# A change to a kernel

A Trainium2 kernel in raw Bass. Each change is traced through the code before it is run; then its result is given, and at the end why.

## The inputs

From the reference program:

~~~python
D_MODEL = 1024
BATCH = 1
SEQ = 128
DEPTH = 2
DEC_BATCH = 1
DEC_SEQ = 256
PAST_LEN = 128
GRID_W = 64
ROPE_BASE = 10000.0
N_HEADS = 8
N_KV_HEADS = 2
GROUPS = N_HEADS // N_KV_HEADS
HEAD_DIM = 64
WINDOW = 128
BLOCK = 128
Q_DIM = N_HEADS * HEAD_DIM
KV_DIM = N_KV_HEADS * HEAD_DIM
POOL_SIZES = (2, 4, 8, 16)
N_POOL_GROUPS = len(POOL_SIZES)
POOL_DIM = D_MODEL // 2
POOL_GROUP_DIM = POOL_DIM // N_POOL_GROUPS
IN_DIM = Q_DIM + 2 * KV_DIM + POOL_DIM
MIX_OUT = Q_DIM + POOL_DIM
CONV_DIM = D_MODEL
CONV_WIDTH = 31
N_KEYS = 128
N_EXPERTS = N_KEYS * N_KEYS
PEER_HEADS = 8
PEER_QDIM = 256
PEER_HALF = PEER_QDIM // 2
PEER_TOPK = 16
PEER_CHUNK = 128
N_ATTN_LAYERS = (DEPTH + 1) // 2
N_CONV_LAYERS = DEPTH // 2
EPS = 1e-6
NEG = -1e30
kernel_name = "hybrid_prefix_diffusion_step"
_drawn_inputs = setup_inputs
def setup_inputs(seed: int = 0) -> dict:
    key = jax.random.key(seed)
    ks = iter(jax.random.split(key, 40))
    nrm = lambda shape, s=1.0: jax.random.normal(next(ks), shape, jnp.float32) * s
    D = D_MODEL
    L, LA, LC = DEPTH, N_ATTN_LAYERS, N_CONV_LAYERS
    return {
        'x_prompt': nrm((BATCH, SEQ, D)),
        'x_sample': nrm((DEC_BATCH, DEC_SEQ, D)),
        'c': nrm((DEC_BATCH, D)),
        'cache_k': nrm((DEC_BATCH, LA, PAST_LEN, N_KV_HEADS, HEAD_DIM)),
        'cache_v': nrm((DEC_BATCH, LA, PAST_LEN, N_KV_HEADS, HEAD_DIM)),
        'c_ctx': nrm((D,)),
        'mod_w': nrm((L, D, 6 * D), 0.5 * D ** -0.5),
        'mod_b': nrm((L, 6 * D), 0.02),
        'norm_mix_g': 1.0 + nrm((L, D), 0.1),
        'norm_ffn_g': 1.0 + nrm((L, D), 0.1),
        'w_in': nrm((LA, D, IN_DIM), D ** -0.5),
        'attn_sink': nrm((LA, N_HEADS)),
        'w_pool': nrm((LA, N_POOL_GROUPS, POOL_GROUP_DIM, POOL_GROUP_DIM), POOL_GROUP_DIM ** -0.5),
        'pool_scale': 1.0 + nrm((LA, POOL_DIM), 0.1),
        'w_out': nrm((LA, MIX_OUT, D), MIX_OUT ** -0.5),
        'conv_w1': nrm((LC, D, 2 * CONV_DIM), D ** -0.5),
        'conv_b1': nrm((LC, 2 * CONV_DIM), 0.02),
        'conv_dw': nrm((LC, CONV_WIDTH, CONV_DIM), CONV_WIDTH ** -0.5),
        'conv_dw_b': nrm((LC, CONV_DIM), 0.02),
        'conv_ln_g': 1.0 + nrm((LC, CONV_DIM), 0.1),
        'conv_ln_b': nrm((LC, CONV_DIM), 0.02),
        'conv_w2': nrm((LC, CONV_DIM, D), CONV_DIM ** -0.5),
        'conv_b2': nrm((LC, D), 0.02),
        'peer_wq': nrm((L, D, PEER_HEADS * PEER_QDIM), D ** -0.5),
        'peer_keys': nrm((L, PEER_HEADS, 2, N_KEYS, PEER_HALF), PEER_HALF ** -0.5),
        'peer_u': nrm((L, N_EXPERTS, D), D ** -0.5),
        'peer_v': nrm((L, N_EXPERTS, D), 1.0),
        'final_norm_g': 1.0 + nrm((D,), 0.1),
    }
def setup_inputs(seed=0):
    import zlib
    import numpy as np
    out = dict(_drawn_inputs(seed))
    spreads = {}
    factors = {'attn_sink': 6.1,
     'conv_b1': 4.651,
     'conv_dw_b': 3.775,
     'conv_ln_b': 4.989,
     'conv_b2': 3.75}
    for name, (base, spread) in spreads.items():
        noise = np.random.default_rng([zlib.crc32(name.encode()), seed]).standard_normal(out[name].shape)
        drawn = base * np.exp(spread * noise) if base else spread * noise
        out[name] = __import__('jax').numpy.asarray(drawn.astype(out[name].dtype))
    for name, factor in factors.items():
        out[name] = (out[name] * factor).astype(out[name].dtype)
    return out
~~~

## The kernel

This version passes the check below. Parts that the changes do not touch are left out, as marked.

~~~python
from contextlib import ExitStack
import concourse.bass as bass
from concourse import mybir
import numpy as np
ALU = mybir.AluOpType
ACT = mybir.ActivationFunctionType
AX = mybir.AxisListType
F32 = mybir.dt.float32
F32R = mybir.dt.float32r
BF16 = mybir.dt.bfloat16
U32 = mybir.dt.uint32
P = 128
D = 1024
KC = D // P
CTX = 128
LAT = 256
T = CTX + LAT
NT = T // P
# ... lines 19 to 21 left out
GRID_W = 64
HEAD_DIM = 64
N_HEADS = 8
PAIRS = N_HEADS // 2
SCALE = HEAD_DIM ** -0.5
WINDOW = 128
PAST = 128
POOL_SIZES = (2, 4, 8, 16)
NG = len(POOL_SIZES)
PAD = max(POOL_SIZES) // 2
POOL_W = PAD + CTX + PAD + LAT + PAD
CONV_WIDTH = 31
CPAD = CONV_WIDTH // 2
CONV_IN = CPAD + CTX + CPAD + LAT + CPAD
CONV_OUT = CONV_IN - 2 * CPAD
CONV_DVE = 6
N_KEYS = 128
PEER_HEADS = 8
HS = 2 * PEER_HEADS
TOPK = 16
LOWEST = -3.0e38
TOK = 4
# ... lines 44 to 50 stand in the diff
SETS = CHUNK // TOK
WORK = 16600
RING = 4
LEAD = 2
MOD_BLOCKS = DEPTH * 6 * KC
MSLOTS = 4
# ... lines 57 to 61 left out
M0, R0 = {}, {}
_m = _r = 0
for _name, _count in SEGMENTS:
    M0[_name], R0[_name] = _m, _r
# ... lines 66 to 71 stand in the diff
        return
    engine.wait_ge(semaphore, count)
def rounds(engine, count, body, peel=False):
# ... lines 75 to 78 left out
def constants():
# ... lines 80 to 82 left out
    rows = (t // GRID_W).astype(np.float32)[None, :] * freqs[:, None]
    cols = (t % GRID_W).astype(np.float32)[None, :] * freqs[:, None]
    ang = np.concatenate([rows, rows, cols, cols, rows, rows, cols, cols], 0).astype(np.float32)
    turn = np.zeros((P, P), np.float32)
# ... lines 87 to 95 left out
    inv = np.zeros((P, NG, T), np.float32)
# ... lines 97 to 105 left out
def build(nc, io):
    ctx = ExitStack()
    with ctx:
        def sb(name, shape, dt=F32):
            return ctx.enter_context(nc.sbuf_tensor(name, shape, dt))
        def sem(name):
            return ctx.enter_context(nc.semaphore(name))
        x = sb("x", [P, KC, T])
        hf = sb("hf", [P, KC, T])
        h_hi = sb("h_hi", [P, KC, T], F32R)
        h_lo = sb("h_lo", [P, KC, T], F32R)
        raw = sb("raw", [P, RING, D])
        w_hi = sb("w_hi", [P, RING, D], F32R)
        w_lo = sb("w_lo", [P, RING, D], F32R)
# ... lines 120 to 129 left out
        sink = sb("sink", [P, N_HEADS])
        pool_scale = sb("pool_scale", [P, NG])
# ... lines 132 to 135 left out
        turn = sb("turn", [P, P])
# ... lines 137 to 139 left out
        iota16 = sb("iota16", [P, TOPK])
        stat = sb("stat", [P, 4, CONV_OUT])
        work = sb("work", [P, WORK])
        ps = ctx.enter_context(nc.psum_tensor("ps", [P, 8, 512], F32))
        PROJ = 0
        ACC = 2
# ... lines 146 to 152 left out
        def region(*shape, at=None):
            if at is not None:
                place[0] = at
            n = int(np.prod(shape))
            v = work[:, place[0]:place[0] + n]
            place[0] += n
            assert place[0] <= WORK, place[0]
            names = "abcd"[:len(shape)]
            return v if len(shape) == 1 else v.rearrange(
                f"p ({' '.join(names)}) -> p {' '.join(names)}", **dict(zip(names, shape)))
# ... lines 163 to 165 left out
        inv = region(NG, T)
        w_pool = region(NG, P)
        cache_k = region(PAST)
        cache_v = region(P)
        qk = region(5, T)
        turned = region(5, LAT)
        v_nat = region(NT, P)
        u_pad = region(NG, POOL_W)
# ... lines 174 to 180 stand in the diff
        conv = region(KC, CONV_OUT)
        conv_sq = region(KC, CONV_OUT)
        glu = region(2, 2, T)
        odd = region(2, CONV_OUT)
        stage = region(2, N_KEYS, CHUNK, at=0)
# ... lines 186 to 195 stand in the diff
        col_key = region(2, T)
# ... lines 197 to 204 stand in the diff
        small_loaded = sem("small_loaded")
        keys_loaded = sem("keys_loaded")
        first_loaded = sem("first_loaded")
        c_loaded = sem("c_loaded")
        mod_raw = [sem(f"mod_raw{j}") for j in range(MSLOTS)]
        raw_ready = [sem(f"raw_ready{j}") for j in range(RING)]
# ... lines 211 to 218 left out
        lo_ready = sem("lo_ready")
        block_done = sem("block_done")
        proj_taken = sem("proj_taken")
# ... lines 222 to 227 left out
        operand_ready = sem("operand_ready")
        dve_order = sem("dve_order")
        act_order = sem("act_order")
        turn_done = sem("turn_done")
        roped = sem("roped")
        logits_done = sem("logits_done")
        max_ready = sem("max_ready")
        exp_ready = sem("exp_ready")
        logits_read = sem("logits_read")
        p_ready = sem("p_ready")
        pt_done = sem("pt_done")
# ... lines 239 to 246 stand in the diff
        gelu_done = sem("gelu_done")
        a_stored = [sem(f"a_stored{j}") for j in range(4)]
        top_ready = sem("top_ready")
# ... lines 250 to 284 left out
        small = [
            (sink[:, :], io["sink"]), (pool_scale[:, :], io["pool_scale"]),
            (b1[:, :], io["b1"]), (dw[:, :, :], io["dw"]), (cvecs[:, :, :], io["cvecs"]),
            (turn[:, :], io["c_turn"]), (ident[:, :], io["c_ident"]), (cos, io["c_cos"]), (sin, io["c_sin"]),
            (mask, io["c_mask"]), (inv, io["c_inv"]), (w_pool, io["w_pool"]), (cache_k, io["cache_k"]),
            (cache_v, io["cache_v"]),
# ... lines 291 to 293 left out
        def _(sp):
# ... lines 295 to 400 left out
            for k in range(0, KC, 2):
                sp.wait_ge(out_ready, k + 2)
                sp.dma_start(io["y"][:, k:k + 2], hf[:, k:k + 2, :]).then_inc(out_stored, 16)
# ... lines 404 to 406 left out
        def _(pool):
            nc.gpsimd.iota(iota_b[:, :], pattern=[[1, P]], base=0, channel_multiplier=0,
                           allow_small_or_imprecise_dtypes=True).then_inc(iota_ready, 1)
            nc.gpsimd.iota(iota16[:, :], pattern=[[1, TOPK]], base=0, channel_multiplier=0,
                           allow_small_or_imprecise_dtypes=True).then_inc(iota_ready, 1)
            def low(m, j):
# ... lines 413 to 422 stand in the diff
            order = [0]
            def settle(ins):
                order[0] += 1
                ins.then_inc(act_order, 1)
                act.wait_ge(act_order, order[0])
            def high(i, step, m, wait_free=True):
                count = i * (16 * step // RING) + 16 * (m // RING + 1)
                act.wait_ge(raw_ready[m % RING], count)
                if wait_free:
                    act.wait_ge(block_done, i * step + (m - RING + 1))
                nc.scalar.activation(w_hi[:, m % RING, :], raw[:, m % RING, :], ACT.Copy).then_inc(hi_ready, 1)
            def ahead(i, step, m):
                if m + LEAD < BLOCKS:
                    high(i, step, m + LEAD, wait_free=m + LEAD >= RING)
            def projected(i, step, m):
                act.wait_ge(block_done, i * step + (m + 1))
# ... lines 439 to 461 left out
            def high_operand(k):
                nc.scalar.activation(h_hi[:, k, :], hf[:, k, :], ACT.Copy).then_inc(hi_part, 1)
            def gated(name, layer, part):
                m0 = M0[name]
                act.wait_ge(mod_ready, [MOD_EARLY - 2 * KC, MOD_BLOCKS][layer] // MSLOTS)
                with act.Fori(0, 2) as i:
                    for j in range(4):
                        ahead(i, 4, m0 + j)
                        projected(i, 4, m0 + j)
                        for g, start, n in SEGS:
# ... lines 472 to 474 left out
                            last = nc.scalar.activation(
                                hf[:, bass.ds(k, 1), start:start + n],
                                ps[:, PROJ + (R0[name] + j) % 2, start:start + n].unsqueeze(1), ACT.Identity,
                                scale=mod[:, col, g:g + 1].rearrange("p a b -> p (a b)"), bias=bias)
                        last.then_inc(proj_taken, 1)
            def attention():
                act.wait_ge(small_loaded, 16 * len(small))
                for c in range(10):
# ... lines 483 to 486 left out
                    src = ps[:, PROJ + (R0["in"] + c) % 2, :]
                    if c < 5:
                        last = nc.scalar.activation(qk[:, c, :], src[:, 0:T], ACT.Copy)
                    elif c < 9:
                        for g, start, n in SEGS:
                            at = PAD * (g + 1) + start
                            last = nc.scalar.activation(u_pad[:, c - 5, at:at + n], src[:, start:start + n], ACT.Copy)
                    else:
                        last = nc.scalar.activation(v_nat.rearrange("p n d -> p (n d)"), src[:, 0:T], ACT.Copy)
                    last.then_inc(proj_taken, 1)
                act.wait_ge(proj_taken, R0["in"] + 10)
                act.dma_start(io["state_k"], qk[:, 4, 0:CTX]).then_inc(state_out, 16)
# ... lines 499 to 536 stand in the diff
                    for j in range(4):
                        ahead(i, 4, M0["w1"] + j)
                        projected(i, 4, M0["w1"] + j)
                        src = ps[:, PROJ + (R0["w1"] + j) % 2, 0:T]
                        s = j // 2
                        if j % 2 == 0:
                            since(act, glu_out, i * 2)
                            nc.scalar.activation(glu[:, s, 0, :], src, ACT.Sigmoid,
                                                 bias=b1[:, bass.ds(i * 2 + (KC + s), 1)]).then_inc(proj_taken, 1)
                        else:
                            nc.scalar.activation(glu[:, s, 1, :], src, ACT.Identity,
                                                 bias=b1[:, bass.ds(i * 2 + s, 1)]).then_inc(proj_taken, 1)
                rounds(act, 4, gates, peel=True)
                for c in range(KC - CONV_DVE):
                    for j in range(CONV_WIDTH):
# ... lines 552 to 555 left out
                        nc.scalar.activation(diag[:, j, :], ident[:, :], ACT.Copy,
                                             scale=dw[:, CONV_DVE + c, j:j + 1]).then_inc(diag_ready, 1)
# ... lines 558 to 575 left out
            def scores(layer):
# ... lines 577 to 581 left out
                def queries(i):
# ... lines 583 to 589 left out
                    def take(j):
                        act.wait_ge(s_done, i * 4 + (layer * HS + j + 1))
                        nc.scalar.activation(
                            s_all[:, :, bass.ds(i * 4 + j, 1), :].rearrange("p n a k -> p n (a k)"),
                            ps[:, ACC + j, 0:T].rearrange("p (n k) -> p n k", n=NT), ACT.Copy).then_inc(s_taken, 1)
# ... lines 595 to 603 left out
            def gelu(layer, i, step, m, r, count):
# ... lines 605 to 607 left out
                nc.scalar.activation(ga[:, j, :], ps[:, PROJ + r % 2, 0:T], ACT.Gelu).then_inc(proj_taken, 1)
                act.wait_ge(proj_taken, i * step + (r + 1))
                act.dma_start(one(a_dram, i * step + count), ga[:, j, :]).then_inc(a_stored[j], 16)
            def experts(layer):
                m0, r0 = M0[f"u{layer}"], R0[f"u{layer}"]
                def plain(i, first=0, count=4):
                    for j in range(first, first + count):
# ... lines 615 to 621 stand in the diff
                    for j in range(2 * SETS):
                        b = UBLOCKS + j
                        ahead(i, 2 * SETS, m0 + b)
                        gelu(layer, i, 2 * SETS, m0 + b, r0 + b, b)
# ... lines 626 to 630 left out
                        nc.scalar.activation(
                            stage[:, s, :, tok:tok + TOK].rearrange("p k t -> p t k"),
                            ps[:, ACC + j % HOTS, :].rearrange("p (t k) -> p t k", k=N_KEYS), ACT.Copy).then_inc(g_taken, 1)
# ... lines 634 to 666 left out
        def _(dve):
            order = [0]
            def settle(ins):
                order[0] += 1
                ins.then_inc(dve_order, 1)
                dve.wait_ge(dve_order, order[0])
# ... lines 673 to 675 left out
            def broad(ap, shape, *axes):
                for a in axes:
                    ap = ap.unsqueeze(a)
                return ap.broadcast_to(shape)
# ... lines 680 to 745 left out
                def low(k):
                    parts[0] += 1
                    dve.wait_ge(hi_part, parts[0])
                    for g, start, count in SEGS:
                        cols = slice(start, start + count)
                        last = stt(h_lo[:, k, cols], hf[:, k, cols], mod_col(layer, 3 * which, k, g),
                                   h_hi[:, k, cols].bitcast(F32), ALU.add, ALU.subtract)
                    last.then_inc(operand_ready, 1)
                pipelined(scaled, low)
            def low_operand(k):
                parts[0] += 1
                dve.wait_ge(hi_part, parts[0])
                tt(h_lo[:, k, :], hf[:, k, :], h_hi[:, k, :].bitcast(F32), ALU.subtract).then_inc(operand_ready, 1)
            def square(k):
                tt(hf[:, k, :], x[:, k, :], x[:, k, :], ALU.mult).then_inc(sq_ready, 1)
            def residual(name):
                for k in range(KC):
                    dve.wait_ge(proj_taken, R0[name] + k + 1)
                    settle(tt(x[:, k, :], x[:, k, :], hf[:, k, :], ALU.add))
                    square(k)
            def attention():
                with dve.Fori(MOD_FIRST // MSLOTS, (MOD_EARLY - 8) // MSLOTS) as i:
                    mod_four(i)
                dve.wait_ge(small_loaded, 16 * len(small))
                dve.wait_ge(turn_done, 1)
                rot = ps[:, ACC:ACC + 3, :].rearrange("p a b -> p (a b)")[:, 0:5 * LAT].rearrange(
                    "p (c t) -> p c t", c=5)
# ... lines 773 to 793 stand in the diff
                    dve.wait_ge(logits_done, n + 1)
                    if n >= 2:
                        dve.wait_ge(pt_done, n - 1)
                    bank = ACC + 2 * b
                    ts(logits[:, b, 0:CTX], ps[:, bank, 0:CTX], SCALE, None, ALU.mult)
                    stt(logits[:, b, CTX:CTX + T], ps[:, bank, CTX:CTX + T], SCALE, mask[:, 0, :], ALU.mult, ALU.add)
                    stt(logits[:, b, CTX + T:CTX + 2 * T], ps[:, bank + 1, 0:T], SCALE, mask[:, 1, :],
                        ALU.mult, ALU.add).then_inc(logits_read, 1)
                    dve.wait_ge(logits_read, n + 1)
# ... lines 803 to 806 left out
                    ts(sm[:, b, 1, :], sm[:, b, 1, :], -1.0, None, ALU.mult).then_inc(max_ready, 1)
                def back(n):
                    b = n % 2
                    dve.wait_ge(exp_ready, n + 1)
# ... lines 811 to 813 left out
                    for piece, width in enumerate((CTX, T, T)):
                        part = logits[:, b, start:start + width]
                        last = ts(part, part, sm[:, b, 4, piece:piece + 1], None, ALU.mult)
                        start += width
                    last.then_inc(p_ready, 1)
                front(0)
# ... lines 820 to 828 stand in the diff
                mod_scales([1])
                residual("out")
            def convolution():
                def product(i, s):
                    dve.wait_ge(proj_taken, i * 4 + (R0["w1"] + 2 * s + 2))
                    for g, start, n in SEGS:
                        at = CPAD * (g + 1) + start
# ... lines 836 to 838 left out
                def taps(k, first, end):
                    if first == 0:
                        dve.wait_ge(glu_out, k + 1)
                    for j in range(first, end):
                        src = a_pad[:, bass.ds(k, 1), j:j + CONV_OUT]
# ... lines 844 to 872 left out
                for k in range(KC):
                    tt(conv[:, k, :], conv[:, k, :], stat[:, 0, :], ALU.subtract).then_inc(centred, 1)
                dve.wait_ge(mean_done, 2)
                scale_of(ACC + 1, CONV_OUT)
                def scaled(k):
                    tt(conv[:, k, :], conv[:, k, :], stat[:, 2, :], ALU.mult).then_inc(z_ready, 1)
                pipelined(scaled, low_operand)
                residual("w2")
# ... lines 881 to 886 stand in the diff
                    for t, c in each:
                        last = nc.vector.max(vals[:, t, c, 0:8], s_all[:, t, c, :])
# ... lines 889 to 895 left out
                    for t, c in each:
                        last = nc.vector.max(vals[:, t, c, 8:16], s_all[:, t, c, :])
                    settle(last)
# ... lines 899 to 946 stand in the diff
                settle(nc.vector.tensor_reduce(gsum[:, 0, :], e, AX.X, ALU.add))
                settle(nc.vector.reciprocal(gsum[:, 1, :], gsum[:, 0, :]))
                tt(e, e, broad(gsum[:, 1, :], [P, NT * PEER_HEADS, TOPK], 2), ALU.mult).then_inc(sel_ready, 1)
# ... lines 950 to 973 left out
            def sweep(layer):
# ... lines 975 to 1005 left out
                for k in range(KC):
                    if k < KC - 1:
                        dve.wait_ge(y_done, layer * (KC - 1) + k + 1)
                    else:
                        dve.wait_ge(block_done, M0[f"v{layer}"] + N_KEYS)
                    for g, start, n in SEGS:
                        cols = slice(start, start + n)
# ... lines 1013 to 1025 left out
            normalise(2 * DEPTH)
        @block.tensor
        def _(pe):
# ... lines 1029 to 1052 stand in the diff
                    pe.wait_ge(sq_ready, n * KC + k + 1)
# ... lines 1054 to 1081 stand in the diff
                    if n >= 2:
                        pe.wait_ge(logits_read, n - 1)
                    bank = ACC + 2 * (n % 2)
                    mm(ps[:, bank, 0:CTX], qk[rows, c, 0:CTX], qk[rows, 4, 0:CTX], start=True, stop=True)
                    for b in range(2):
                        out = ps[:, bank, CTX:CTX + T] if b == 0 else ps[:, bank + 1, 0:T]
                        q = qk[rows, c, CTX + b * P:CTX + (b + 1) * P]
# ... lines 1089 to 1097 stand in the diff
                    flat = ps[:, 6:8, :].rearrange("p a b -> p (a b)")
                    for s in range(7):
# ... lines 1100 to 1127 stand in the diff
                    k = CONV_DVE + c
                    pe.wait_ge(glu_out, k + 1)
                    for j in range(CONV_WIDTH):
# ... lines 1131 to 1148 left out
            def scores(layer):
                m0, r0 = M0[f"wq{layer}"], R0[f"wq{layer}"]
                pe.wait_ge(keys_loaded, 16 * (layer + 1))
                def queries(i):
                    def score(j):
                        pe.wait_ge(proj_taken, i * 4 + (r0 + j + 1))
                        if j == 0:
                            since(pe, s_taken, i * 4 + layer * HS)
                        for t in range(NT):
                            last = mm(ps[:, ACC + j, t * P:(t + 1) * P], ga[:, j, t * P:(t + 1) * P],
# ... lines 1159 to 1165 stand in the diff
                    score(3)
                rounds(pe, HS // 4, queries, peel=True)
            def experts(layer):
                m0, r0 = M0[f"u{layer}"], R0[f"u{layer}"]
# ... lines 1170 to 1177 stand in the diff
                        last = nc.tensor.transpose(ps[:, ACC + a, t * P:(t + 1) * P], sel[:, s, t, :], ident[:, :])
                last.then_inc(cols_done, 1)
                def with_table(i):
# ... lines 1181 to 1227 left out
        rows, cols = w.shape
# ... lines 1229 to 1231 left out
    heads = [h for c in range(PAIRS) for h in (c, c + PAIRS)]
# ... lines 1233 to 1245 left out
        "sink": np.tile(i["attn_sink"][0][None, :], (P, 1)),
# ... lines 1247 to 1271 left out
    for n, shape in OUTS.items():
# ... lines 1273 to 1280 left out
~~~

## The check

Each version is built for the chip and then run in the instruction-level simulator with its race detector on. The run must end, and the outputs must be finite and agree with the reference within bounds. A version can fail by a data race, a semaphore race, a deadlock, NaN or inf, wrong values, a read of memory that it has not written, or a refusal by the build. The simulator fills memory that was never written with NaN and refuses most reads of bytes that still belong to an earlier tile.

## Change 1, to the kernel above

~~~diff
--- before.py
+++ after.py
@@ -44,7 +44,7 @@
 CHUNK = 32
 NCHUNK = T // CHUNK
 GBLOCKS = T // TOK
-TAIL = 2
+TAIL = 4
 UBLOCKS = N_KEYS - GBLOCKS - TAIL
 QUAD = 4
 HOTS = 4
@@ -66,6 +66,7 @@
     _m += _count
     _r += 0 if _name[0] == "v" else _count
 BLOCKS = _m
+AHEAD = 10 + LEAD
 SEGS = ((0, 0, CTX), (1, CTX, LAT))
 def since(engine, semaphore, count):
     if isinstance(count, int) and count <= 0:
@@ -174,7 +175,8 @@
         sum_a = region(NG, POOL_W)
         sum_b = region(NG, POOL_W)
         logits = region(2, CTX + 2 * (PAST + LAT))
-        p_t = region(CTX + 2 * (PAST + LAT))
+        p_t0 = region(CTX + 2 * (PAST + LAT))
+        p_t = (p_t0, turned.rearrange("p c t -> p (c t)")[:, 0:CTX + 2 * (PAST + LAT)])
         sm = region(2, 5, 3)
         pooled = region(NG, T)
         a_pad = region(KC, CONV_IN, at=0)
@@ -186,10 +188,10 @@
         s_all = region(NT, HS, N_KEYS, at=0)
         vals = region(NT, HS, TOPK)
         key_us = region(NT, HS, TOPK)
-        key_f = region(HS, TOPK)
-        pos_u = region(3, P)
-        pos_f = region(2, P)
-        top = region(P)
+        key_f = region(HS // 2, TOPK)
+        pos_u = region(3, P // 2)
+        pos_f = region(2, P // 2)
+        top = region(P // 2)
         after_topk = place[0]
         sel = region(4, NT, P, at=max(after_topk, 2 * N_KEYS * CHUNK))
         gsum = region(2, NT * PEER_HEADS)
@@ -197,8 +199,8 @@
         col_g = region(3, T)
         col_b = region(T // 2).bitcast(BF16)
         after_cols = place[0]
-        cand = hf[:, :, :].rearrange("p k t -> p (k t)")[:, 0:PEER_HEADS * TOPK * TOPK].rearrange(
-            "p (h a b) -> p h a b", h=PEER_HEADS, a=TOPK)
+        cand = hf[:, :, :].rearrange("p k t -> p (k t)")[:, 0:PEER_HEADS // 2 * TOPK * TOPK].rearrange(
+            "p (h a b) -> p h a b", a=TOPK, b=TOPK)
         g_in = region(2, NCHUNK, QUAD * CHUNK, at=after_cols)
         wf = region(2, T)
         a_in = region(4, T, at=2 * N_KEYS * CHUNK)
@@ -239,8 +241,10 @@
         pt_copied = sem("pt_copied")
         att_done = sem("att_done")
         att_taken = sem("att_taken")
+        window_done = sem("window_done")
         pooled_ready = sem("pooled_ready")
         mixed_done = sem("mixed_done")
+        mixed_taken = sem("mixed_taken")
         state_out = sem("state_out")
         s_done = sem("s_done")
         s_taken = sem("s_taken")
@@ -413,10 +417,36 @@
                 pool.wait_ge(hi_ready, m + 1)
                 nc.gpsimd.tensor_tensor(w_lo[:, j % RING, :], raw[:, j % RING, :],
                                         w_hi[:, j % RING, :].bitcast(F32), ALU.subtract).then_inc(lo_ready, 1)
-            with pool.Fori(0, BLOCKS // 8) as i:
+            for m in range(AHEAD):
+                low(m, m)
+            pool.wait_ge(small_loaded, 16 * len(small))
+            pool.wait_ge(proj_taken, R0["in"] + 9)
+            steps = [0]
+            def settle(ins):
+                steps[0] += 1
+                ins.then_inc(window_done, 1)
+                pool.wait_ge(window_done, steps[0])
+            tt = nc.gpsimd.tensor_tensor
+            src, dst = u_pad, sum_a
+            for g, w in enumerate(POOL_SIZES):
+                half = w // 2
+                back, fore = (1, 0) if w == 2 else (half // 2, half // 2)
+                settle(tt(dst[:, g:NG, half:POOL_W - half + 1], src[:, g:NG, half - back:POOL_W - half + 1 - back],
+                          src[:, g:NG, half + fore:POOL_W - half + 1 + fore], ALU.add))
+                for s, start, n in SEGS:
+                    at = PAD * (s + 1) + start
+                    last = tt(pooled[:, g, start:start + n], dst[:, g, at:at + n], inv[:, g, start:start + n], ALU.mult)
+                settle(last)
+                for s, start, n in SEGS:
+                    at = PAD * (s + 1) + start
+                    last = tt(pooled[:, g, start:start + n], pooled[:, g, start:start + n],
+                              u_pad[:, g, at:at + n], ALU.subtract)
+                last.then_inc(pooled_ready, 1)
+                src, dst = dst, (sum_b if dst is sum_a else sum_a)
+            with pool.Fori(0, (BLOCKS - AHEAD) // 8) as i:
                 for j in range(8):
-                    low(i * 8 + j, j)
-            for m in range(BLOCKS // 8 * 8, BLOCKS):
+                    low(i * 8 + (AHEAD + j), j)
+            for m in range((BLOCKS - AHEAD) // 8 * 8 + AHEAD, BLOCKS):
                 low(m, m)
         @block.scalar
         def _(act):
@@ -499,38 +529,43 @@
                 act.dma_start(io["state_v"], v_nat[:, 0, :]).then_inc(state_out, 16)
                 def transposed(n):
                     act.wait_ge(pt_done, n + 1)
-                    if n >= 1:
-                        act.wait_ge(att_done, n)
-                    nc.scalar.activation(p_t, ps[:, 6:8, :].rearrange("p a b -> p (a b)")[:, 0:CTX + 2 * T],
+                    if n >= 2:
+                        act.wait_ge(att_done, n - 1)
+                    nc.scalar.activation(p_t[n % 2], ps[:, 6:8, :].rearrange("p a b -> p (a b)")[:, 0:CTX + 2 * T],
                                          ACT.Copy).then_inc(pt_copied, 1)
                 def pair(c):
                     act.wait_ge(att_done, 2 * c + 2)
                     nc.scalar.activation(hf[:, c, :], ps[:, PROJ + c % 2, 0:T], ACT.Copy).then_inc(att_taken, 1)
                     act.wait_ge(att_taken, c + 1)
                     high_operand(c)
-                for n in range(N_HEADS):
-                    b = n % 2
-                    head = n // 2 + PAIRS * (n % 2)
-                    act.wait_ge(max_ready, n + 1)
-                    start = 0
-                    for piece, width in enumerate((CTX, T, T)):
-                        part = logits[:, b, start:start + width]
-                        nc.scalar.activation(part, part, ACT.Exp, bias=sm[:, b, 1, piece:piece + 1],
-                                             accum_out=sm[:, b, 2, piece:piece + 1])
-                        start += width
-                    nc.scalar.activation(sm[:, b, 3, :], sm[:, b, 1, :], ACT.Exp,
-                                         bias=sink[:, head:head + 1]).then_inc(exp_ready, 1)
+                def mixed(g):
+                    act.wait_ge(mixed_done, g + 1)
+                    nc.scalar.activation(hf[:, PAIRS + g, :], ps[:, PROJ + 1, 0:T], ACT.Identity,
+                                         scale=pool_scale[:, g:g + 1]).then_inc(mixed_taken, 1)
+                    act.wait_ge(mixed_taken, g + 1)
+                    high_operand(PAIRS + g)
+                for n in range(N_HEADS + 1):
+                    if n < N_HEADS:
+                        b = n % 2
+                        head = n // 2 + PAIRS * (n % 2)
+                        act.wait_ge(max_ready, n + 1)
+                        start = 0
+                        for piece, width in enumerate((CTX, T, T)):
+                            part = logits[:, b, start:start + width]
+                            nc.scalar.activation(part, part, ACT.Exp, bias=sm[:, b, 1, piece:piece + 1],
+                                                 accum_out=sm[:, b, 2, piece:piece + 1])
+                            start += width
+                        nc.scalar.activation(sm[:, b, 3, :], sm[:, b, 1, :], ACT.Exp,
+                                             bias=sink[:, head:head + 1]).then_inc(exp_ready, 1)
+                    if n - 1 in (1, 2):
+                        mixed(2 * (n - 2))
                     if n >= 1:
                         transposed(n - 1)
-                        if n % 2 == 0:
-                            pair(n // 2 - 1)
-                transposed(N_HEADS - 1)
+                    if n - 1 in (1, 2):
+                        mixed(2 * (n - 2) + 1)
+                    if n >= 4 and n % 2 == 0:
+                        pair(n // 2 - 2)
                 pair(PAIRS - 1)
-                for g in range(NG):
-                    act.wait_ge(mixed_done, g + 1)
-                    settle(nc.scalar.activation(hf[:, PAIRS + g, :], ps[:, ACC + g, 0:T], ACT.Identity,
-                                                scale=pool_scale[:, g:g + 1]))
-                    high_operand(PAIRS + g)
                 gated("out", 0, 2)
             def convolution():
                 def gates(i):
@@ -615,7 +650,6 @@
                         ahead(i, 4, m0 + j)
                         gelu(layer, i, 4, m0 + j, r0 + j, j)
                 rounds(act, UBLOCKS // 4, plain, peel=layer == 0)
-                plain(0, UBLOCKS // 4 * 4, UBLOCKS % 4)
                 act.wait_ge(top_ready, layer + 1)
                 nc.scalar.activation(sel[:, 3], sel[:, 0], ACT.Exp).then_inc(exp_done, 1)
                 def with_table(i):
@@ -773,21 +807,6 @@
                 tt(turned, rot, broad(sin, [P, 5, LAT], 1), ALU.mult)
                 settle(tt(qk[:, :, CTX:T], qk[:, :, CTX:T], broad(cos, [P, 5, LAT], 1), ALU.mult))
                 tt(qk[:, :, CTX:T], qk[:, :, CTX:T], turned, ALU.add).then_inc(roped, 1)
-                dve.wait_ge(proj_taken, R0["in"] + 9)
-                src, dst = u_pad, sum_a
-                lo = 0
-                for g, w in enumerate(POOL_SIZES):
-                    half = w // 2
-                    back, fore = (1, 0) if w == 2 else (half // 2, half // 2)
-                    settle(tt(dst[:, g:NG, half:POOL_W - half + 1], src[:, g:NG, half - back:POOL_W - half + 1 - back],
-                              src[:, g:NG, half + fore:POOL_W - half + 1 + fore], ALU.add))
-                    for s, start, n in SEGS:
-                        at = PAD * (s + 1) + start
-                        settle(tt(pooled[:, g, start:start + n], dst[:, g, at:at + n], inv[:, g, start:start + n], ALU.mult))
-                        last = tt(pooled[:, g, start:start + n], pooled[:, g, start:start + n],
-                                  u_pad[:, g, at:at + n], ALU.subtract)
-                    last.then_inc(pooled_ready, 1)
-                    src, dst = dst, (sum_b if dst is sum_a else sum_a)
                 def front(n):
                     b = n % 2
                     head = n // 2 + PAIRS * (n % 2)
@@ -820,9 +839,14 @@
                 for n in range(1, N_HEADS):
                     front(n)
                     back(n - 1)
+                    if n == 4:
+                        for g in range(NG):
+                            low_operand(PAIRS + g)
+                    if n >= 5 and n % 2:
+                        low_operand((n - 5) // 2)
                 back(N_HEADS - 1)
-                for k in range(KC):
-                    low_operand(k)
+                low_operand(PAIRS - 2)
+                low_operand(PAIRS - 1)
                 with dve.Fori((MOD_EARLY - 8) // MSLOTS, MOD_EARLY // MSLOTS) as i:
                     mod_four(i)
                 dve.wait_ge(mod_ready, MOD_EARLY // MSLOTS)
@@ -881,6 +905,52 @@
             def top_keys(layer):
                 dve.wait_ge(iota_ready, 2)
                 key_u = key_us.bitcast(U32)
+                half = PEER_HEADS // 2
+                def candidates(part):
+                    shape = [P, half, TOPK, TOPK]
+                    heads = slice(part * half, (part + 1) * half)
+                    chosen = slice(part * half * TOPK, (part + 1) * half * TOPK)
+                    iota = iota16[:, :].unsqueeze(1).unsqueeze(1).broadcast_to(shape)
+                    pos = pos_u.bitcast(U32)
+                    flat = cand.rearrange("p h a b -> p h (a b)")
+                    for t in range(NT):
+                        nc.vector.tensor_copy(key_f, key_u[:, t, 2 * part * half:2 * (part + 1) * half])
+                        pairs = vals[:, t].rearrange("p (h s) k -> p h s k", s=2)[:, heads]
+                        settle(tt(cand, broad(pairs[:, :, 0, :], shape, 3), broad(pairs[:, :, 1, :], shape, 2), ALU.add))
+                        low = [slice(h * TOPK, h * TOPK + 8) for h in range(half)]
+                        high = [slice(h * TOPK + 8, (h + 1) * TOPK) for h in range(half)]
+                        for h in range(half):
+                            last = nc.vector.max(top[:, low[h]], flat[:, h, :])
+                        settle(last)
+                        for h in range(half):
+                            last = nc.vector.max_index(pos[:, 0, low[h]], top[:, low[h]], flat[:, h, :])
+                        settle(last)
+                        for h in range(half):
+                            last = nc.vector.match_replace(flat[:, h, :], top[:, low[h]], flat[:, h, :], LOWEST)
+                        settle(last)
+                        for h in range(half):
+                            last = nc.vector.max(top[:, high[h]], flat[:, h, :])
+                        settle(last)
+                        for h in range(half):
+                            last = nc.vector.max_index(pos[:, 0, high[h]], top[:, high[h]], flat[:, h, :])
+                        settle(last)
+                        ts(pos[:, 1, :], pos[:, 0, :], 4, None, ALU.logical_shift_right)
+                        settle(ts(pos[:, 2, :], pos[:, 0, :], TOPK - 1, None, ALU.bitwise_and))
+                        settle(nc.vector.tensor_copy(pos_f, pos[:, 1:3, :]))
+                        keys_of = key_f.rearrange("p (h s) k -> p h s k", s=2)
+                        hot = cand
+                        for side in range(2):
+                            rank = pos_f[:, side, :].rearrange("p (h k) -> p h k", h=half)
+                            settle(tt(hot, broad(rank, shape, 3), iota, ALU.is_equal))
+                            settle(tt(hot, hot, broad(keys_of[:, :, side, :], shape, 2), ALU.mult))
+                            settle(nc.vector.tensor_reduce(
+                                sel[:, 1 + side, t, chosen].rearrange("p (h k) -> p h k", h=half), hot, AX.X, ALU.add))
+                        best = top.rearrange("p (h k) -> p h k", h=half)
+                        last = tt(sel[:, 0, t, chosen].rearrange("p (h k) -> p h k", h=half), best,
+                                  best[:, :, 0:1].broadcast_to([P, half, TOPK]), ALU.subtract)
+                        if t < NT - 1:
+                            settle(last)
+                    return last
                 for q in range(HS // 4):
                     dve.wait_ge(s_taken, layer * HS + 4 * (q + 1))
                     each = [(t, c) for t in range(NT) for c in range(4 * q, 4 * q + 4)]
@@ -899,48 +969,9 @@
                     for t, c in each:
                         last = nc.vector.max_index(key_u[:, t, c, 8:16], vals[:, t, c, 8:16], s_all[:, t, c, :])
                     settle(last)
-                for t in range(NT):
-                    val = vals[:, t]
-                    nc.vector.tensor_copy(key_f, key_u[:, t])
-                    pairs = val.rearrange("p (h s) k -> p h s k", s=2)
-                    shape = [P, PEER_HEADS, TOPK, TOPK]
-                    settle(tt(cand, broad(pairs[:, :, 0, :], shape, 3), broad(pairs[:, :, 1, :], shape, 2), ALU.add))
-                    pos = pos_u.bitcast(U32)
-                    flat = cand.rearrange("p h a b -> p h (a b)")
-                    for h in range(PEER_HEADS):
-                        last = nc.vector.max(top[:, h * TOPK:h * TOPK + 8], flat[:, h, :])
-                    settle(last)
-                    for h in range(PEER_HEADS):
-                        last = nc.vector.max_index(pos[:, 0, h * TOPK:h * TOPK + 8], top[:, h * TOPK:h * TOPK + 8],
-                                                   flat[:, h, :])
-                    settle(last)
-                    for h in range(PEER_HEADS):
-                        last = nc.vector.match_replace(flat[:, h, :], top[:, h * TOPK:h * TOPK + 8], flat[:, h, :], LOWEST)
-                    settle(last)
-                    for h in range(PEER_HEADS):
-                        last = nc.vector.max(top[:, h * TOPK + 8:(h + 1) * TOPK], flat[:, h, :])
-                    settle(last)
-                    for h in range(PEER_HEADS):
-                        last = nc.vector.max_index(pos[:, 0, h * TOPK + 8:(h + 1) * TOPK],
-                                                   top[:, h * TOPK + 8:(h + 1) * TOPK], flat[:, h, :])
-                    settle(last)
-                    ts(pos[:, 1, :], pos[:, 0, :], 4, None, ALU.logical_shift_right)
-                    settle(ts(pos[:, 2, :], pos[:, 0, :], TOPK - 1, None, ALU.bitwise_and))
-                    settle(nc.vector.tensor_copy(pos_f, pos[:, 1:3, :]))
-                    keys_of = key_f.rearrange("p (h s) k -> p h s k", s=2)
-                    hot = cand
-                    for side in range(2):
-                        rank = pos_f[:, side, :].rearrange("p (h k) -> p h k", h=PEER_HEADS)
-                        iota = iota16[:, :].unsqueeze(1).unsqueeze(1).broadcast_to(shape)
-                        settle(tt(hot, broad(rank, shape, 3), iota, ALU.is_equal))
-                        settle(tt(hot, hot, broad(keys_of[:, :, side, :], shape, 2), ALU.mult))
-                        settle(nc.vector.tensor_reduce(sel[:, 1 + side, t, :].rearrange("p (h k) -> p h k", h=PEER_HEADS),
-                                                       hot, AX.X, ALU.add))
-                    best = top.rearrange("p (h k) -> p h k", h=PEER_HEADS)
-                    last = tt(sel[:, 0, t, :].rearrange("p (h k) -> p h k", h=PEER_HEADS), best,
-                              best[:, :, 0:1].broadcast_to([P, PEER_HEADS, TOPK]), ALU.subtract)
-                    if t < NT - 1:
-                        settle(last)
+                    if q == 1:
+                        settle(candidates(0))
+                last = candidates(1)
                 last.then_inc(top_ready, 1)
                 dve.wait_ge(exp_done, layer + 1)
                 e = sel[:, 3].rearrange("p n (h k) -> p (n h) k", k=TOPK)
@@ -1029,24 +1060,25 @@
             mm = nc.tensor.matmul
             pe.wait_ge(consts_ready, 1)
             operands = [0]
-            def project(i, step, m, r, fresh=False):
+            def project(i, step, m, r, fresh=()):
                 pe.wait_ge(lo_ready, i * step + (m + 1))
                 if r >= 2:
                     pe.wait_ge(proj_taken, i * step + (r - 1))
                 out, s = ps[:, PROJ + r % 2, 0:T], m % RING
-                for k in range(KC):
+                for n, k in enumerate(fresh or range(KC)):
                     if fresh:
                         operands[0] += 1
                         pe.wait_ge(operand_ready, operands[0])
                     cols = slice(k * P, (k + 1) * P)
-                    mm(out, w_hi[:, s, cols], h_hi[:, k, :], start=k == 0, stop=False)
+                    mm(out, w_hi[:, s, cols], h_hi[:, k, :], start=n == 0, stop=False)
                     mm(out, w_hi[:, s, cols], h_lo[:, k, :], start=False, stop=False)
-                    last = mm(out, w_lo[:, s, cols], h_hi[:, k, :], start=False, stop=k == KC - 1)
+                    last = mm(out, w_lo[:, s, cols], h_hi[:, k, :], start=False, stop=n == KC - 1)
                 last.then_inc(block_done, 1)
-            def blocks(name):
+            def blocks(name, chunks=range(KC)):
                 def four(i):
                     for j in range(4):
-                        project(i, 4, M0[name] + j, R0[name] + j, fresh=isinstance(i, int) and i + j == 0)
+                        first = isinstance(i, int) and i + j == 0
+                        project(i, 4, M0[name] + j, R0[name] + j, fresh=chunks if first else ())
                 rounds(pe, dict(SEGMENTS)[name] // 4, four, peel=True)
             def column_sums(n):
                 for k in range(KC):
@@ -1054,28 +1086,6 @@
                     last = mm(ps[:, ACC, 0:T], ones[:, :], hf[:, k, :], start=k == 0, stop=k == KC - 1)
                 last.then_inc(stat_ready, 1)
             def attention():
-                for c in range(9):
-                    project(0, 0, M0["in"] + c, R0["in"] + c, fresh=c == 0)
-                m, r = M0["in"] + 9, R0["in"] + 9
-                pe.wait_ge(lo_ready, m + 1)
-                pe.wait_ge(proj_taken, r - 1)
-                for t in range(NT):
-                    out = ps[:, PROJ + r % 2, t * P:(t + 1) * P]
-                    rows = slice(t * P, (t + 1) * P)
-                    for k in range(KC):
-                        cols = slice(k * P, (k + 1) * P)
-                        mm(out, h_hi[:, k, rows], w_hi[:, m % RING, cols], start=k == 0, stop=False)
-                        mm(out, h_hi[:, k, rows], w_lo[:, m % RING, cols], start=False, stop=False)
-                        last = mm(out, h_lo[:, k, rows], w_hi[:, m % RING, cols], start=False, stop=k == KC - 1)
-                last.then_inc(block_done, 1)
-                pe.wait_ge(small_loaded, 16 * len(small))
-                pe.wait_ge(proj_taken, R0["in"] + 5)
-                for c in range(5):
-                    last = mm(ps[:, ACC + c // 2, (c % 2) * LAT:(c % 2 + 1) * LAT], turn[:, :], qk[:, c, CTX:T],
-                              start=True, stop=True)
-                last.then_inc(turn_done, 1)
-                pe.wait_ge(proj_taken, R0["in"] + 10)
-                pe.wait_ge(roped, 1)
                 def scores_of(n):
                     c, kv = n // 2, n % 2
                     rows = slice(HEAD_DIM * kv, HEAD_DIM * (kv + 1))
@@ -1089,9 +1099,30 @@
                         mm(out[:, 0:PAST], q, cache_k[rows, :], start=True, stop=True)
                         last = mm(out[:, PAST:], q, qk[rows, 4, CTX:T], start=True, stop=True)
                     last.then_inc(logits_done, 1)
-                def values_of(n):
-                    c, kv = n // 2, n % 2
-                    rows = slice(HEAD_DIM * kv, HEAD_DIM * (kv + 1))
+                for c in range(9):
+                    project(0, 0, M0["in"] + c, R0["in"] + c, fresh=range(KC) if c == 0 else ())
+                    if c == 5:
+                        pe.wait_ge(small_loaded, 16 * len(small))
+                        pe.wait_ge(proj_taken, R0["in"] + 5)
+                        for q in range(5):
+                            last = mm(ps[:, ACC + q // 2, (q % 2) * LAT:(q % 2 + 1) * LAT], turn[:, :],
+                                      qk[:, q, CTX:T], start=True, stop=True)
+                        last.then_inc(turn_done, 1)
+                pe.wait_ge(roped, 1)
+                scores_of(0)
+                m, r = M0["in"] + 9, R0["in"] + 9
+                pe.wait_ge(lo_ready, m + 1)
+                pe.wait_ge(proj_taken, r - 1)
+                for t in range(NT):
+                    out = ps[:, PROJ + r % 2, t * P:(t + 1) * P]
+                    rows = slice(t * P, (t + 1) * P)
+                    for k in range(KC):
+                        cols = slice(k * P, (k + 1) * P)
+                        mm(out, h_hi[:, k, rows], w_hi[:, m % RING, cols], start=k == 0, stop=False)
+                        mm(out, h_hi[:, k, rows], w_lo[:, m % RING, cols], start=False, stop=False)
+                        last = mm(out, h_lo[:, k, rows], w_hi[:, m % RING, cols], start=False, stop=k == KC - 1)
+                last.then_inc(block_done, 1)
+                def transposes_of(n):
                     pe.wait_ge(p_ready, n + 1)
                     if n >= 1:
                         pe.wait_ge(pt_copied, n)
@@ -1100,28 +1131,41 @@
                         last = nc.tensor.transpose(flat[:, s * P:(s + 1) * P], logits[:, n % 2, s * P:(s + 1) * P],
                                                    ident[:, :])
                     last.then_inc(pt_done, 1)
+                def values_of(n):
+                    c, kv = n // 2, n % 2
+                    rows = slice(HEAD_DIM * kv, HEAD_DIM * (kv + 1))
                     pe.wait_ge(pt_copied, n + 1)
                     if kv == 0 and c >= 2:
                         pe.wait_ge(att_taken, c - 1)
+                    if n == 2:
+                        pe.wait_ge(mixed_taken, NG)
                     lat = (cache_v[:, rows], v_nat[:, 1, rows], v_nat[:, 2, rows])
                     s = 0
                     for piece, vs in enumerate(((v_nat[:, 0, rows],), lat, lat)):
                         for a, v in enumerate(vs):
-                            last = mm(ps[rows, PROJ + c % 2, piece * P:(piece + 1) * P], v, p_t[:, s * P:(s + 1) * P],
-                                      start=a == 0, stop=a == len(vs) - 1)
+                            last = mm(ps[rows, PROJ + c % 2, piece * P:(piece + 1) * P], v,
+                                      p_t[n % 2][:, s * P:(s + 1) * P], start=a == 0, stop=a == len(vs) - 1)
                             s += 1
                     last.then_inc(att_done, 1)
-                scores_of(0)
-                for n in range(1, N_HEADS):
-                    scores_of(n)
-                    values_of(n - 1)
+                def mix(g):
+                    pe.wait_ge(pooled_ready, g + 1)
+                    if g >= 1:
+                        pe.wait_ge(mixed_taken, g)
+                    mm(ps[:, PROJ + 1, 0:T], w_pool[:, g, :], pooled[:, g, :], start=True, stop=True).then_inc(mixed_done, 1)
+                for n in range(N_HEADS):
+                    if n == 1:
+                        pe.wait_ge(proj_taken, R0["in"] + 10)
+                    if n in (1, 2):
+                        mix(2 * (n - 1))
+                    if n + 1 < N_HEADS:
+                        scores_of(n + 1)
+                    transposes_of(n)
+                    if n in (1, 2):
+                        mix(2 * (n - 1) + 1)
+                    if n >= 1:
+                        values_of(n - 1)
                 values_of(N_HEADS - 1)
-                pe.wait_ge(logits_read, N_HEADS)
-                for g in range(NG):
-                    pe.wait_ge(pooled_ready, g + 1)
-                    mm(ps[:, ACC + g, 0:T], w_pool[:, g, :], pooled[:, g, :],
-                       start=True, stop=True).then_inc(mixed_done, 1)
-                blocks("out")
+                blocks("out", [*range(PAIRS, KC), *range(PAIRS)])
             def convolution():
                 blocks("w1")
                 for c in range(KC - CONV_DVE):
@@ -1159,7 +1203,7 @@
                                       keys[:, bass.ds(i * 4 + j, 1), :].rearrange("p a k -> p (a k)"),
                                       start=True, stop=True)
                         last.then_inc(s_done, 1)
-                    project(i, 4, m0, r0, fresh=isinstance(i, int) and i == 0)
+                    project(i, 4, m0, r0, fresh=range(KC) if isinstance(i, int) and i == 0 else ())
                     for j in range(1, 4):
                         project(i, 4, m0 + j, r0 + j)
                         score(j - 1)
@@ -1170,8 +1214,6 @@
                 with pe.Fori(0, UBLOCKS // 4) as i:
                     for j in range(4):
                         project(i, 4, m0 + j, r0 + j)
-                for j in range(UBLOCKS // 4 * 4, UBLOCKS):
-                    project(0, 0, m0 + j, r0 + j)
                 pe.wait_ge(sel_ready, layer + 1)
                 for a, s in enumerate((1, 2, 3)):
                     for t in range(NT):
~~~

### Trace

1. Hunks in order.
 - `TAIL` 2→4, so `UBLOCKS` = 128-96-4 = 28.
 - `AHEAD` = 12.
 - `p_t` becomes a pair, its second half inside `turned`.
 - The top-k scratch is halved. `cand` is halved in `hf`.
 - New semaphores `window_done` and `mixed_taken`.
 - Pool: 12 `low` calls, then the pooling windows, then the loop.
 - ACT: `transposed` waits one head less, `mixed` moves to bank `PROJ + 1`, and `pair` is issued later.
 - ACT experts: the leftover `plain` call is removed.
 - DVE: windows removed, `low_operand` calls spread, `candidates` split in halves.
 - PE: `fresh` becomes a chunk order. Turn, scores, transposes, values and mixes are interleaved, and the `logits_read` wait before the mixes is removed.

2. Sizes. The top-k area is s_all 3·16·128 = 6144, vals 768, key_us 768, key_f 128, pos_u 192, pos_f 128, top 64, total 8192. `2 * N_KEYS * CHUNK` is also 8192, so `sel` starts exactly at the end and overlaps no top-k scratch. `turned` holds 5·256 = 1280 columns, and the second `p_t` needs 128+2·384 = 896, so it fits. 28 is divisible by 4, so dropping the remainder calls on ACT and PE loses no block.

3. Is `turned` free when ACT writes `p_t[1]`? The last DVE reader is the add that increments `roped`. PE waits `roped` before `scores_of(0)`, and `transposed(1)` waits for `pt_done` 2, which comes later on PE. The chain is closed by `pe.wait_ge(roped, 1)`. Reuse of `p_t[0]` by n=2 waits `att_done` 1, when `values_of(0)` has read it.

4. Pool stage. Pool reads `u_pad` after `proj_taken` R0+9, which covers the copies c=5..8. `inv` is covered by `small_loaded`. All operands are SBUF, so Pool may touch them. For g=0, dst `sum_a` is settled, both `pooled` products are settled, and the subtract signals `pooled_ready`. For g=1, `sum_b` is written from the settled `sum_a`. For g=2, `sum_a` is overwritten after `settle(last)` of g=1, whose sum had read it. The pad fills are in left-out lines. Can Pool's pause starve PE? Up to `lo_ready` 12 is issued first, and blocks 0..9 plus 10 and 11 lie inside that. ACT supplies `hi` for 10 and 11 through `ahead` at c=8 and 9, so nothing there needs a window.

5. Early turn. At c=5 PE writes banks 2, 3, 4 after `proj_taken` 5. The column sums in bank 2 were consumed before the operands existed. `scores_of(0)` writes banks 2 and 3 after `roped`, so DVE has finished with `rot`. It needs neither `v_nat` nor `u_pad`. `scores_of(1)` writes banks 4 and 5, also behind `roped`.

6. Deadlock trace, early heads.
 - PE n=0: scores 1, transposes 0. DVE front(1), back(0) supply `p_ready` 1. ACT runs exp 0, exp 1, transposed 0.
 - PE n=1: `proj_taken` R0+10, mix 0, scores 2, transposes 1, then mix 1 waits `mixed_taken` 1. ACT at n=2 needs `max_ready` 3, supplied through scores 2, then does mixed 0, transposed 1, mixed 1.
 - PE values 0 follows, needing `pt_copied` 1.
 - PE n=2: mix 2 (`mixed_taken` 2), scores 3, transposes 2, mix 3, values 1. ACT n=3: exp 3, mixed 2, transposed 2 (needs `att_done` 1, present), mixed 3. No cycle.

7. Middle and end. PE n=3: scores 4, transposes 3, values 2 behind `mixed_taken` 4, which protects bank 1. DVE n=4 runs front 4, back 3, then the low parts of chunks 4..7, whose `hi_part` increments were issued by ACT at n=3. ACT pair(0) is at n=4, pair(1) at n=6, pair(2) at n=8, pair(3) last. DVE takes chunks 0 at n=5, 1 at n=7, 2 and 3 after back(7). The `hi_part` order 4,5,6,7,0,1,2,3 agrees on both sides, and so does `[*range(PAIRS, KC), *range(PAIRS)]` on PE.

8. Banks of `values_of`. c=2 (n=4, 5) writes bank 0 and waits `att_taken` 1. c=3 (n=6) writes bank 1 and waits `att_taken` 2. The reads of bank 0 by pair(2) (`att_taken` 3) and of bank 1 by pair(3) (`att_taken` 4) need another guard before the "out" blocks write those banks.

9. What guards the first "out" block? After `values_of(7)` PE runs `project` with r = R0["out"]. The segment table is left out; with "in" first at 0 and its 10 blocks followed by "out", r=10, bank 0. Its waits: `lo_ready` 11, supplied early (step 4); `proj_taken` r-1 = 9, already past; `operand_ready` for the first listed chunk, chunk 4, whose increment DVE gave at n=4. Then `mm(out, ..., start=n == 0, ...)` writes bank 0.

10. Is pair(2) ordered before that by something else? ACT at n=8 runs `transposed(7)`, then `pair(2)`: wait `att_done` 6, then read `ps[:, PROJ + 0, 0:T]`. The last ACT signal PE consumes is `pt_copied` 8 in `values_of(7)`, and it is raised by the instruction before pair(2)'s read. `p_ready` 8 depends on exp 7, also before it. `operand_ready` for chunks 4..7 depends on much older ACT work. The first PE wait that implies pair(2) is the one for chunk 2, the seventh in the order. By then chunks 4, 5, 6, 7 have already written the bank. The read and the write are unordered.

11. Did the earlier version order it? It issued pair(2) at n=6, before exp 7, so `p_ready` 8 covered it. Its low operands also all came after back(7). The later `pair` and the early chunks together removed that. If the parity were the other one, the first block would write bank 1 against pair(3), which is even later, so the finding does not hang on the hidden table.

12. Consequence. The Trainium skill's PSUM page says a TensorE write and a ScalarE read in one bank and quadrant at once collide and return wrong data, and asks for a semaphore guard by bank. Engines order only through semaphores, and none connects this pair.

13. Remaining places. In `candidates`, `key_f` for heads 0..3 takes columns 0..7, matching `(h s)`. The q=1 call follows a settle covering those columns. `chosen` halves are disjoint, and `settle(candidates(0))` precedes reuse of the scratch. `hf` as `cand` follows the layer's operands, already read through `hi_part` by ACT before the scores. Nothing wrong found.

14. Weighing. Layout, deadlock and arithmetic hold. The unordered pair on the PROJ bank between ACT's pair(2) read and PE's first "out" matmul exists in the program's order itself, so a race detector should report it before any output is compared.

Verdict before the run: it fails with a data race (chance of passing: 7 in 100).

### Result

The version failed with a data race.

~~~text
PsumBankConflict: PSUM bank conflict (core 0): PE WRITE(ps) and the earlier Activation READ(ps) both use PSUM bank 0, partitions 0-31, and nothing orders them: the earlier instruction is Activation instruction #99 and engine PE is only synchronized with Activation instructions through #98.
Prior Instruction I-1296 : ACT Activation wait:S[att_done]>=6 out=[dt.float32@hf_set+768:[[3072, 128], [1, 384]]] in=[dt.float32@ps_set:[[4096, 128], [1, 384]], 0, 1, 0] func=ActivationFunctionType.Copy  update:S[att_taken]++1
Current Instruction I-12300 :  PE Matmult wait:S[operand_ready]>=9 out=[dt.float32@ps_set:[[4096, 128], [1, 384]]] in=[dt.float32r@h_hi_set+1536:[[3072, 128], [1, 384]], dt.float32r@w_hi_set+2560:[[4096, 128], [1, 128]]] start_tensor_calc=True stop_tensor_calc=False tile_size=(128, 128) tile_position=(0, 0) 
~~~

## Trying a fix

Step 10 found it: Activation #99, waiting `att_done` 6, is `pair(2)`'s read of bank 0; PE's write waiting `operand_ready` 9 is the first "out" matmul, ordered only through #98. PE must wait for `att_taken` 3 before that block.

~~~diff
--- before.py
+++ after.py
@@ -1166,4 +1166,5 @@
                         values_of(n - 1)
                 values_of(N_HEADS - 1)
+                pe.wait_ge(att_taken, PAIRS - 1)
                 blocks("out", [*range(PAIRS, KC), *range(PAIRS)])
             def convolution():
~~~

`att_taken` 3 follows `pair(2)`'s read. The next block's bank 1 is covered because the first block waits for chunk 3, prepared after `pair(3)`. `values_of(5)` has already supplied `att_done` 6, so no cycle arises, and the fourth increment is ordered after the third. Left-out lines using `TAIL` or the moved top-k regions may still hide a second fault; that is the main risk. Chance of passing: 84 in 100.

The patched version passed the check.

The run confirms the repair; the patched version was not run on a chip. The wait cures the race without more order than needed: it covers bank 0 through `pair(2)`, and bank 1 was already covered by the first block's wait for chunk 3. It gives up just the unsafe early start of that block on the six chunks whose operands do not depend on `pair(2)`, which are 4 to 7, 0 and 1; the new chunk order stays. The forecast's risk about left-out lines did not show up.

## Why change 1 failed

The Trainium skill's PSUM page gives the rule: a TensorE write and a ScalarE read of one bank and quadrant need a semaphore between them. In the kernel before the change, `pair(2)` was issued at n = 6, before exp 7, so `p_ready` 8 covered it. A chip could raise a collision or copy overwritten data; whether the two overlap in time was not run.

The trace in hindsight. The trace's verdict was right. Step 10 decided it, and its claim that `pt_copied` 8 is "raised by the instruction before pair(2)'s read" held.

Step 7 is false in "whose `hi_part` increments were issued by ACT at n=3": `mixed(0)` and `mixed(1)` run at n = 2, so chunks 4 and 5 come from n = 2 and only 6 and 7 from n = 3.

Step 11 is false in "The later `pair` and the early chunks together removed that": the later `pair` alone did. With the old chunk order the first matmul would wait for chunk 0, prepared after `back(7)`; that implies exp 7, which ACT now runs before `pair(2)`.

Step 9 rested on the left-out segment table; the message settles bank 0. Step 13, on `hf` reused as `cand`, leaned on left-out lines. The patched version passed, so no second fault was hidden behind the race in this check.

To carry over. When a PSUM evacuation is issued later on its engine, or a consumer's chunk order is changed, find for the next writer of that bank the wait that implies the evacuation itself, not the instruction before it.
